# A change to a kernel

A Trainium2 kernel in raw Bass. Each change is traced through the code before it is run; then its result is given, and at the end why.

## The inputs

From the reference program:

~~~python
D_MODEL = 1024
BATCH = 1
SEQ = 256
DEPTH = 2
CHUNK = 64
Q_BLOCK = 128
MLA_HEADS = 8
MLA_NOPE = 64
MLA_ROPE = 32
MLA_V = 64
Q_LORA = 384
KV_LORA = 256
ROPE_THETA = 10000.0
SB_HEADS = 8
SB_DIM = 64
C_HEADS = 16
C_DIM = 64
LEFT_CHUNKS = 8
BAND = (LEFT_CHUNKS + 1) * CHUNK
REL_CLIP = 256
D_FF = -(-8 * D_MODEL // (3 * 256)) * 256
EVEN_IN = Q_LORA + KV_LORA + MLA_ROPE + 3 * SB_HEADS * SB_DIM
MIX_EVEN = MLA_HEADS * MLA_V + SB_HEADS * SB_DIM
MIX_ODD = C_HEADS * C_DIM
N_EVEN = (DEPTH + 1) // 2
N_ODD = DEPTH // 2
RMS_EPS = 1e-6
DEPTH_2 = 1
HEAD_DIM = 64
W_BR = D_MODEL // 2
N_BRANCH = 3
H_A = W_BR // HEAD_DIM
MOBA_BLOCK = 256
MOBA_TOPK = 3
MOBA_QCHUNK = 32
DIL_PAIRS = ((128, 1), (512, 4), (2048, 16))
N_DIL = len(DIL_PAIRS)
H_B = W_BR // HEAD_DIM
DIL_QCHUNK = 64
H_C = W_BR // HEAD_DIM
KV_C = 2
SWA_WINDOW = 128
N_BUCKETS = 32
REL_MAX_DIST = 2048
H_TOT = H_A + N_DIL * H_B + H_C
OFF_A = 0
OFF_B = H_A
OFF_C = H_A + N_DIL * H_B
EPS = 1e-6
def setup_inputs(seed=0):
    out = dict(first_inputs(seed))
    for name, value in second_inputs(seed + 1).items():
        if name != "x":
            out[name + "_2"] = value
    return out
def setup_inputs(seed=0):
    import zlib
    import numpy as np
    out = dict(_drawn_inputs(seed))
    spreads = {}
    factors = {'ev_g_cq': 8.0,
     'ev_g_ckv': 6.355,
     'od_rel_bias': 4.66,
     'ln_g_2': 8.0,
     'qk_g_2': 8.0,
     'sinks_2': 189.834,
     'rel_bias_2': 2.863}
    for name, (base, spread) in spreads.items():
        noise = np.random.default_rng([zlib.crc32(name.encode()), seed]).standard_normal(out[name].shape)
        drawn = base * np.exp(spread * noise) if base else spread * noise
        out[name] = __import__('jax').numpy.asarray(drawn.astype(out[name].dtype))
    for name, factor in factors.items():
        out[name] = (out[name] * factor).astype(out[name].dtype)
    return out
~~~

## The kernel

This version passes the check below. Parts that the changes do not touch are left out, as marked.

~~~python
import math
from contextlib import ExitStack
import numpy as np
import concourse.bass as bass
from concourse import mybir
P = 128
TB = 2
S = TB * P
D = 1024
KT = D // P
FF = 2816
FT = 256
NF = FF // FT
UNIT = 2048
RING = 3
HD = 64
MLA_QK = 96
BR = 512
# ... lines 19 to 22 left out
STICK_TOP = 30.0 * HD ** 0.5
# ... lines 24 to 31 left out
class Ordinals:
    def __init__(self):
# ... lines 34 to 36 left out
        self.pair = 0
        self.turn = 0
        self.bank = 0
# ... lines 40 to 44 left out
def build_program(nc, x, w_in0, g_cq, w_uq, g_ckv, w_ukv, w_out0, w_qkv, rel_band, w_out1, g_mix, g_ffn,
# ... lines 46 to 51 left out
    with ctx:
        def sb(name, shape, dt=f32):
            return ctx.enter_context(nc.sbuf_tensor(name, shape, dt))
        def sem(name):
            return ctx.enter_context(nc.semaphore(name))
        h = sb("h", [P, TB, D])
        uT_hi = sb("uT_hi", [P, KT, S], f32r)
        uT_lo = sb("uT_lo", [P, KT, S], f32r)
        oT_hi = sb("oT_hi", [P, KT, S], f32r)
        oT_lo = sb("oT_lo", [P, KT, S], f32r)
        w_raw = sb("w_raw", [P, RING, UNIT])
        w_hi = sb("w_hi", [P, RING, UNIT], f32r)
        w_lo = sb("w_lo", [P, RING, UNIT], f32r)
        bias = sb("bias", [P, 4, 8, S])
        qkv = sb("qkv", [P, 3, TB, BR])
        qkT = sb("qkT", [P, 4, 512])
        logit = sb("logit", [P, 3, 2, 384])
        prT = sb("prT", [P, 2, 2, 384])
        heads = sb("heads", [P, TB, 40, HD])
        square = sb("square", [P, TB, BR])
        square_flat = square[:, :, :].rearrange("p b c -> p (b c)")
        ident = sb("ident", [P, P])
        m_chunk = sb("m_chunk", [P, S])
# ... lines 75 to 89 left out
        flat_bias = bias[:, :, :, :].rearrange("p a b c -> p (a b c)")
        flat_heads = heads[:, :, :, :].rearrange("p a b c -> p (a b c)")
        flat_qkv = qkv[:, :, :, :].rearrange("p a b c -> p (a b c)")
# ... lines 93 to 99 left out
        keeps = [flat_bias[:, 768 * i:768 * i + 768].rearrange("p (j c) -> p j c", j=2) for i in range(2)]
        sticks = [flat_bias[:, 768 * i:768 * i + 768].rearrange("p (j c) -> p j c", j=2) for i in (2, 3)]
        kT_mla = flat_bias[:, 4352:6400].rearrange("p (t c) -> p t c", t=4)
        k_rot = flat_bias[:, 6400:6464].rearrange("p (b c) -> p b c", b=TB)
        cq = flat_bias[:, 6528:7296].rearrange("p (b c) -> p b c", b=TB)
        ckv = flat_bias[:, 7296:7808].rearrange("p (b c) -> p b c", b=TB)
        q_mla = flat_heads[:, 0:1536].rearrange("p (b n c) -> p b n c", b=TB, c=MLA_QK)
        k_mla = flat_heads[:, 1536:3072].rearrange("p (b n c) -> p b n c", b=TB, c=MLA_QK)
        v_mla = flat_heads[:, 3072:4096].rearrange("p (b c) -> p b c", b=TB)
        swish = flat_bias[:, 2048:5120].rearrange("p (i b c) -> p i b c", i=3, b=TB)
        branch_out = flat_logit[:, 0:1024].rearrange("p (b c) -> p b c", b=TB)
        gain_rows = flat_logit[0:GAIN_ROWS, 0:P]
# ... lines 112 to 117 stand in the diff
        dist_m = flat_heads[0:40, 384:384 + REL]
        acc = [ctx.enter_context(nc.psum_tensor(f"acc{i}", [P, 512], f32)) for i in range(4)]
        pair_ps = ctx.enter_context(nc.psum_tensor("pair_ps", [P, 2, 512], f32))
        turn_ps = ctx.enter_context(nc.psum_tensor("turn_ps", [P, 2, 512], f32))
        qkT_ps, out_ps = acc[2], acc[3][:, :]
        turn_banks = [turn_ps[:, 0, :], turn_ps[:, 1, :]]
# ... lines 124 to 128 left out
        qk_banks = [qkT_ps[:, :]] + acc_banks
# ... lines 130 to 133 left out
        def probs_of(kind, t):
            return mla_probs[t] if kind == "mla" else logit[:, t % 3, :, :]
        def out_bank(kind, t):
            return pair_banks[t % 2] if kind == "mla" or (kind == "band" and t > 3) else out_ps
# ... lines 138 to 163 left out
        qkT_read = sem("qkT_read")
# ... lines 165 to 168 left out
        keep_done = sem("keep_done")
        prT_done = sem("prT_done")
        prT_act = sem("prT_act")
        prT_dve = sem("prT_dve")
        normed = sem("normed")
# ... lines 174 to 179 stand in the diff
        gated = sem("gated")
        gate_exp = sem("gate_exp")
        tab_done = sem("tab_done")
        rel_ready = sem("rel_ready")
        rel_stored = sem("rel_stored")
# ... lines 185 to 190 left out
        def since(e, s, v):
            if isinstance(v, int) and v <= 0:
                return
            e.wait_ge(s, v)
        def key_cols(blk):
            return (slice(0, 128), slice(128, 256)) if blk == 0 else (slice(128, 384), slice(0, 256))
        def back(cols):
            return slice(S - cols.stop, S - cols.start)
        block = ctx.enter_context(nc.Block())
        @block.sync
        def _(sp):
# ... lines 202 to 204 left out
            def load(parts):
                since(sp, lo_done, n.unit - (RING - 1))
# ... lines 207 to 209 left out
            def rows(w, kt0, nkt, cols):
                return w[kt0 * P:(kt0 + nkt) * P, cols].rearrange("(k p) c -> p k c", p=P)
            def view(nkt, width):
                return w_raw[:, n.slot, 0:nkt * width].rearrange("p (k c) -> p k c", k=nkt)
            def chunk_units(w, nkt, cols, width):
                for kt0 in range(0, nkt, 4):
                    m = min(4, nkt - kt0)
                    load([(view(m, width), rows(w, kt0, m, cols))])
            def proj_units(w, order=(0, 2, 4, 6)):
                for kt0 in order:
                    load([(view(2, D), rows(w, kt0, 2, slice(0, D)))])
            def step_units(layer, c):
                for kt0 in (0, 4):
                    v = view(4, 2 * FT)
                    load([(v[:, :, 0:FT], rows(w_gate[layer], kt0, 4, bass.ds(c * FT, FT))),
                          (v[:, :, FT:2 * FT], rows(w_up[layer], kt0, 4, bass.ds(c * FT, FT)))])
# ... lines 226 to 240 left out
            def head_units(w, q0, k_off, half):
                for kt0 in (0, 4):
                    v = view(4, 512)
                    load([(v[:, :, 256 * i:256 * i + 256],
                           rows(w, kt0, 4, bass.ds(q0 + k_off * i + 256 * half, 256))) for i in range(2)])
# ... lines 246 to 273 left out
            for c0 in (6656, 7936):
                chunk_units(w_in2, KT, slice(c0, c0 + 512), 512)
            for i in range(3):
                for half in range(2):
                    c0 = 8448 + D * i + 512 * half
                    chunk_units(w_in2, KT, slice(c0, c0 + 512), 512)
# ... lines 280 to 287 left out
        def _(pool):
# ... lines 289 to 297 left out
            def windows(rows, first, width, count):
                return bass.AP(rows.tensor, first, [[1, P], [width, count], [1, S]])
# ... lines 300 to 316 left out
        def _(pe):
            n = Ordinals()
            n.h, n.fresh, n.late = 0, None, None
            mm, transpose = nc.tensor.matmul, nc.tensor.transpose
# ... lines 321 to 324 left out
            def half_unit(o, x_hi, x_lo, kts, parts, blk, first, last):
# ... lines 326 to 329 left out
                for k, kt in enumerate(kts):
# ... lines 331 to 335 left out
                    done = mm(o, xl, wh[:, k, :], start=False, stop=last and k == len(kts) - 1)
# ... lines 337 to 339 left out
            def chunk_unit(x_hi, x_lo, kts, width, first, last, between=None):
                pe.wait_ge(lo_done, n.unit + 1)
                parts = unit_parts(len(kts), width)
                for blk in range(TB):
                    if between:
                        between(blk)
                    if first:
                        since(pe, acc_read, n.chunk * 2 + (blk - 1))
                    done = half_unit(acc[blk][:, 0:width], x_hi, x_lo, kts, parts, blk, first, last)
                    if blk == 0 and last:
# ... lines 350 to 352 left out
                if last:
# ... lines 354 to 358 left out
            def proj_half(kts, blk, first, last, ahead=0):
# ... lines 360 to 363 left out
                for k, kt in enumerate(kts):
                    xh, xl = oT_hi[:, kt, tokens(blk)], oT_lo[:, kt, tokens(blk)]
                    for i, (xp, wp) in enumerate(((xh, wh), (xh, wl), (xl, wh))):
                        for half in range(2):
                            done = mm(acc[2 * blk + half][:, :], xp, wp[:, k, 512 * half:512 * half + 512],
                                      start=first and k == 0 and i == 0, stop=last and k == 1 and i == 2)
                if blk == 0 and last:
# ... lines 371 to 374 left out
            def proj_unit(kts, first, last):
                for blk in range(TB):
                    proj_half(kts, blk, first, last)
            def turn(tile, nkt, banks):
                for k in range(nkt):
                    for blk in range(TB):
                        c0 = (k % 2) * S + blk * P
                        done = transpose(banks[k // 2][:, c0:c0 + P], tile(k, blk), ident[:, :])
                    if k % 2 or k == nkt - 1:
                        done.then_inc(turned, 1)
                        n.bank = n.bank + 1
            def turn_part(norm, blk, part):
                for kt in range(4 * part, 4 * part + 4):
                    c0 = (kt % 2) * S + blk * P
                    done = transpose(stream_banks[norm][kt // 2][:, c0:c0 + P], h[:, blk, P * kt:P * kt + P], ident[:, :])
                    if blk == 1 and kt % 2:
                        done.then_inc(turned, 1)
            def turn_input():
# ... lines 393 to 395 left out
                n.fresh = n.bank
                n.bank = n.bank + 4
            def closing_unit(kt0, ahead=0, norm=None):
# ... lines 399 to 401 left out
                def piece(blk, half):
                    for k, kt in enumerate((kt0, kt0 + 1)):
                        xh, xl = oT_hi[:, kt, tokens(blk)], oT_lo[:, kt, tokens(blk)]
                        for j, (xp, wp) in enumerate(((xh, wh), (xh, wl), (xl, wh))):
                            done = mm(acc[2 * blk + half][:, :], xp, wp[:, k, 512 * half:512 * half + 512],
# ... lines 407 to 411 left out
                if norm is not None:
# ... lines 413 to 415 left out
                if norm is not None:
# ... lines 417 to 421 left out
                if norm is None:
# ... lines 423 to 429 left out
                n.fresh = n.bank
                n.bank = n.bank + 4
                n.h = added + 4
            def turn_pair(kind, t, banks=(0,)):
                qkT_ps = qk_banks[banks[t % len(banks)]]
                since(pe, qkT_read, n.turn - min(t, len(banks) - 1))
                turn_tokens(t, qkT_ps)
            def turn_tokens(t, bank):
                for i in range(4):
                    src = qkv[:, i // 2, i % 2, P * (t % 4):P * (t % 4) + P]
                    done = transpose(bank[:, P * i:P * i + P], src, ident[:, :])
                done.then_inc(qkT_done, 1)
                n.turn = n.turn + 1
            def turn_heads(tile, t, bank):
                for i in range(4):
                    done = transpose(bank[0:MLA_QK, P * i:P * i + P], tile[:, i % 2, 2 * t + i // 2, :], ident[:, :])
                done.then_inc(qkT_done, 1)
                n.turn = n.turn + 1
            def logits(kind, t, pair0, turn0):
                pe.wait_ge(qkT_read, turn0 + (t + 1))
                since(pe, logit_read, pair0 + t)
                for j in range(2):
                    if kind == "mla":
                        q, k = [tile[0:MLA_QK, t, S * j:S * j + S] for tile in (qkT, kT_mla)]
                    else:
                        q, k = [qkT[HD * j:HD * j + HD, t % 4, S * i:S * i + S] for i in range(2)]
                    mm(pair_ps[:, j, 0:128], q[:, 0:128], k[:, 0:128], start=True, stop=True)
                    done = mm(pair_ps[:, j, 128:384], q[:, 128:256], k, start=True, stop=True)
                done.then_inc(logit_done, 1)
            def turn_probs(kind, t, pair0):
                if kind == "mla" or kind == "band":
# ... lines 461 to 463 left out
                since(pe, prT_act, pair0 + t)
                since(pe, prT_dve, pair0 + t)
                for j in range(2):
                    for i in range(3):
                        done = transpose(turn_ps[:, j, P * i:P * i + P], probs_of(kind, t)[:, j, P * i:P * i + P],
                                         ident[:, :])
                done.then_inc(prT_done, 1)
            def values(kind, t, pair0):
# ... lines 472 to 494 stand in the diff
                if lag <= s < 4 + lag:
                    turn_probs(kind, s - lag, pair0)
                if lag < s:
                    values(kind, s - lag - 1, pair0)
            def group_ready(qk, copied):
                pe.wait_ge(qk_ready, qk)
                pe.wait_ge(acc_read, copied)
# ... lines 502 to 508 stand in the diff
                    for k0 in (0, 4):
# ... lines 510 to 518 stand in the diff
                        if s == 1:
                            turn_pair(kind, 3)
# ... lines 521 to 526 stand in the diff
                    for step in between[blk]:
                        step()
                chunk_unit(x_hi, x_lo, kts, width, first, last, run)
            def chunk_of(width, *between):
                for i, k0 in enumerate((0, 4)):
                    halves(uT_hi, uT_lo, range(k0, k0 + 4), width, k0 == 0, k0 == 4, between[2 * i:2 * i + 2])
            def output_piece(kt0, i, blk, halves=(0, 1), first=False, last=False):
# ... lines 534 to 537 left out
                for k, kt in enumerate((kt0, kt0 + 1)):
                    xh, xl = oT_hi[:, kt, tokens(blk)], oT_lo[:, kt, tokens(blk)]
                    for j, (xp, wp) in enumerate(((xh, wh), (xh, wl), (xl, wh))):
                        for half in halves:
                            done = mm(acc[2 * blk + half][:, :], xp, wp[:, k, 512 * half:512 * half + 512],
                                      start=first and k == 0 and j == 0, stop=last and k == 1 and j == 2)
                return done
            def band_mixer():
                pair0, turn0, copied = n.pair, n.turn, 2 * n.chunk
                def turned(t, after):
                    def run():
                        pe.wait_ge(acc_read, copied + after)
                        since(pe, qkT_read, turn0 + t)
                        turn_tokens(t, qkT_ps[:, :])
                    return run
                def logs(t):
                    return lambda: logits("band", t, pair0, turn0)
                def probs(t):
                    return lambda: turn_probs("band", t, pair0)
                def vals(t):
                    def run():
                        pe.wait_ge(acc_read, copied + (6 if t < 4 else 12))
# ... lines 560 to 570 left out
                pe.wait_ge(out_read, pair0 + 4)
                pe.wait_ge(qkT_read, turn0 + 8)
# ... lines 573 to 584 left out
                pe.wait_ge(out_read, pair0 + 6)
                output_piece(4, 2, 0)
                output_piece(4, 2, 1).then_inc(unit_used, 1)
                n.pair = pair0 + 8
                pe.wait_ge(out_read, n.pair)
                closing_unit(6, 3, FFN1)
            def first_mixer():
                def distances():
                    pe.wait_ge(consts, CONSTS)
                    pe.wait_ge(gains_set, 2)
                    mm(acc[2][0:40, 0:REL], tabT[:, :], onehot[:, :], start=True, stop=True).then_inc(tab_done, 1)
                def stick_turns(t0, copied):
                    def run():
                        pe.wait_ge(acc_read, copied)
                        if t0 == 0:
                            pe.wait_ge(rel_ready, 1)
                        else:
                            pe.wait_ge(turned_lo, n.bank)
# ... lines 603 to 614 left out
                def turn_cq():
                    pe.wait_ge(acc_read, 4)
                    pe.wait_ge(qkT_read, 2)
                    turn(lambda k, blk: cq[:, blk, P * k:P * k + P], 3, side_banks)
                def turn_ckv():
                    pe.wait_ge(acc_read, 8)
                    pe.wait_ge(qkT_read, 3)
# ... lines 622 to 632 left out
                def turn_mla(tile, t, i):
                    before = {3: 1, 4: 2, 7: 6}
                    if i in before:
                        pe.wait_ge(qkT_read, 4 + before[i])
                    turn_heads(tile, t, mla_banks[i])
                order = (4, 6, 0, 2)
                def turn_probs_and_values(t):
                    if t == 0:
                        pe.wait_ge(logit_read, 8)
                    values("mla", t, 4)
                    turn_probs("mla", t + 1, 4)
                def out_piece(i, blk, halves=(0, 1), first=False, last=False):
                    return output_piece(order[i], i, blk, halves, first, last)
# ... lines 646 to 651 left out
                pe.wait_ge(turned_lo, n.bank - 1)
                halves(oT_hi, oT_lo, range(3), 384, True, True, (none, (sb_values(0),)))
                halves(oT_hi, oT_lo, range(3), 384, True, True, ((sb_probs(2),), (sb_values(1),)))
                pe.wait_ge(turned_lo, n.bank)
# ... lines 656 to 662 left out
                pe.wait_ge(out_read, 4)
                pe.wait_ge(qkT_read, 4 + 3)
                out_piece(0, 1, first=True)
                turn_keys(1)
                logits("mla", 0, 4, 8)
# ... lines 668 to 670 left out
                logits("mla", 1, 4, 8)
                out_piece(1, 0, (0,))
                turn_keys(3)
                logits("mla", 2, 4, 8)
                out_piece(1, 0, (1,))
                pe.wait_ge(qkT_read, 12)
                turn_probs("mla", 0, 4)
                logits("mla", 3, 4, 8)
# ... lines 679 to 681 left out
                pe.wait_ge(out_read, 6)
# ... lines 683 to 685 left out
                values("mla", 3, 4)
                n.pair = 8
                pe.wait_ge(out_read, 8)
                closing_unit(2, 3, FFN0)
            def swiglu(norm):
                n0, b0 = n.written, n.bank
# ... lines 692 to 702 left out
                def turn_hidden(c):
                    pe.wait_ge(u_ready, n0 + c + 1)
                    since(pe, turned_lo, b0 + c)
                    turn(lambda k, blk: hid[:, blk, P * k:P * k + P], 2, turn_banks)
                def down(c, first, last):
                    pe.wait_ge(turned_lo, b0 + c + 1)
                    proj_unit((0, 1), first, last)
# ... lines 710 to 724 left out
                n.written, n.bank = n0 + NF, b0 + NF
                closing_unit(0, norm=norm)
            pe.wait_ge(tables, TABLES)
            transpose(acc[3][:, 0:GAIN_ROWS], gain_rows, ident[0:GAIN_ROWS, 0:GAIN_ROWS])
            transpose(acc[3][0:32, 64:104], tab, ident[0:40, 0:40]).then_inc(tables_T, 1)
# ... lines 730 to 733 left out
            swiglu(LN2)
            project((512, 512, 512))
            u0, c0, p0, t0 = n.unit, n.chunk, n.pair, n.turn
            with pe.Fori(0, 3) as g:
                n.unit, n.chunk, n.pair, n.turn = u0 + g * 6, c0 + g * 3, p0 + g * 4, t0 + g * 4
# ... lines 739 to 745 stand in the diff
                n.written += 1
                pe.wait_ge(u_ready, n.written)
                o = heads[:, :, HEAD0[i]:HEAD0[i] + 8, :].rearrange("p b n d -> p b (n d)")
                turn(lambda k, blk: o[:, blk, P * k:P * k + P], 4, turn_banks)
                for half in range(2):
                    if i or half:
                        chunk(uT_hi, uT_lo, KT, 512)
                    pe.wait_ge(turned_lo, n.bank)
# ... lines 754 to 758 left out
            pe.wait_ge(turned_lo, n.bank)
# ... lines 760 to 763 left out
            pe.wait_ge(turned_lo, n.bank)
# ... lines 765 to 767 left out
        def _(act):
# ... lines 769 to 773 left out
            small = [(ident[:, :], identity),
# ... lines 775 to 780 left out
                     (gain_rows[QK_COL:QK_COL + 6, 0:HD], qk_g), (gain_rows[QK_COL:QK_COL + 6, HD:P], qk_g),
# ... lines 782 to 784 left out
            act.add_instruction(mybir.InstLoadActFuncSet(
                name=nc.get_next_instruction_name(), engine=mybir.EngineType.Activation,
                act_func_set_id=LN_EXP_TABLES, ins=[], outs=[]))
# ... lines 788 to 791 left out
            def round_unit(ahead=2, width=UNIT):
                slot = (n.slot + ahead) % RING
                act.wait_ge(raw_full[slot], raw_target(n, ahead))
                since(act, unit_used, n.unit + ahead - (RING - 1))
                activation(w_hi[:, slot, 0:width], w_raw[:, slot, 0:width], ACT.Copy).then_inc(hi_done, 1)
            def raw_target(n, ahead):
                return n.raw_base + ((n.raw_local + ahead) // RING + 1) * 32
            def slot_step(width=UNIT, ahead_exists=True):
# ... lines 800 to 807 left out
            def split_banks(dst, kt0, nkt, banks, norm=None):
                for k0 in range(0, nkt, 2):
                    m = min(2, nkt - k0)
                    act.wait_ge(turned, n.bank + 1)
                    if norm is None:
                        done = activation(dst[:, kt0 + k0:kt0 + k0 + m, :].rearrange("p k t -> p (k t)"),
                                          banks[k0 // 2][:, 0:m * S], ACT.Copy)
                    else:
                        for k in range(k0, k0 + m):
                            c = GAIN_COL[norm] + k + (kt0 if norm not in (CQ, CKV) else 0)
                            done = activation(dst[:, kt0 + k, :], banks[k0 // 2][:, (k - k0) * S:(k - k0 + 1) * S],
                                              ACT.Copy, scale=gain_T[:, c:c + 1])
                    done.then_inc(turned_hi, 1)
                    n.bank = n.bank + 1
# ... lines 822 to 833 left out
            def stream_norm(norm, gains=None):
                gains = norm if gains is None else gains
                split_banks(uT_hi, 0, 4, stream_banks[gains], gains)
# ... lines 837 to 839 left out
                split_banks(uT_hi, 4, 4, stream_banks[gains][2:], gains)
# ... lines 841 to 861 left out
            def plain(dst, width=512):
                return lambda blk: [(dst(blk), acc[blk][:, 0:width], ACT.Copy, scale_of(blk))]
            def copy_pair(kind, t, pair0, banks=(0,)):
                qkT_ps = qk_banks[banks[t % len(banks)]]
                act.wait_ge(qkT_done, n.turn + 1)
                if kind == "last":
                    activation(qkT[:, t, 0:S], qkT_ps[:, 0:S], ACT.Copy, scale=g_now[:, 0:1])
                    activation(qkT[:, t, S:2 * S], qkT_ps[:, S:2 * S], ACT.Copy,
                               scale=g_now[:, 1:2]).then_inc(qkT_read, 1)
                else:
                    activation(qkT[:, t, :], qkT_ps[:, :], ACT.Copy).then_inc(qkT_read, 1)
                n.turn = n.turn + 1
            def keep_odds(t):
                odds, keep = logit[:, t % 3, :, :], keeps[t % 2]
                act.wait_ge(logit_read, t + 1)
                link(activation(odds, odds, ACT.Exp, scale=HD ** -0.5))
                since(act, prob_done, t - 1)
                link(activation(keep, odds, ACT.Ln, bias=1.0))
                activation(keep, keep, ACT.Exp, scale=-1.0).then_inc(keep_done, 1)
            def exponentiate(kind, t, pair0, head0):
                act.wait_ge(max_done, pair0 + (t + 1) - 4)
                pr = probs_of(kind, t)
                for blk in range(TB):
                    cols = key_cols(blk)[0]
                    for j in range(2):
                        head = slice(2 * (t % 4) + j, 2 * (t % 4) + j + 1)
                        done = activation(pr[:, j, cols], pr[:, j, cols], ACT.Exp,
                                          bias=negmax8[:, blk, head], accum_out=total8[:, blk, head])
                done.then_inc(prob_done, 1)
            def copy_probs(t, pair0):
                act.wait_ge(prT_done, pair0 + (t + 1))
                activation(prT[:, t % 2, 0, :], turn_ps[:, 0, 0:384], ACT.Copy).then_inc(prT_act, 1)
# ... lines 894 to 902 stand in the diff
                    copy_probs(s - 2, pair0)
            def project(chunks, early=0):
                s = 0
                later = None
                for done in chunks:
                    for _ in range(2):
                        if s >= early:
                            slot_step()
                        if later:
                            later()
# ... lines 913 to 924 stand in the diff
                        later()
# ... lines 926 to 936 stand in the diff
                if later:
                    later()
                n.pair = pair0 + 4
            def copy_part(blk, copies):
                copy_block(blk, copies)
                if blk == 1:
                    n.chunk = n.chunk + 1
            def heads_copy(half):
                def run(blk):
                    dst = qkv[:, 0:2, blk, 256 * half:256 * half + 256]
                    copy_part(blk, [(dst, acc[blk][:, :].rearrange("p (i c) -> p i c", i=2), ACT.Copy,
                                     scale_of(blk))])
                return run
            def v_copy(blk):
                copy_part(blk, [(qkv[:, 2, blk, :], acc[blk][:, :], ACT.Copy, scale_of(blk))])
            def turned_copy(dst, bank):
                act.wait_ge(qkT_done, n.turn + 1)
                activation(dst, bank[0:dst.shape[0], :], ACT.Copy).then_inc(qkT_read, 1)
                n.turn = n.turn + 1
            def band_mixer():
                pair0 = n.pair
                def turned(t):
                    turned_copy(qkT[:, t % 4, :], qkT_ps[:, :])
# ... lines 960 to 963 left out
                def outs(t):
                    round_outputs("band", t, pair0, 0)
# ... lines 966 to 989 left out
                outs(0)
# ... lines 991 to 993 left out
                outs(1)
# ... lines 995 to 997 left out
                outs(2)
# ... lines 999 to 1001 left out
                outs(3)
# ... lines 1003 to 1020 left out
                outs(4)
                probs(6)
                slot_step()
                outs(5)
                probs(7)
                outs(6)
                slot_step()
                outs(7)
                n.pair = pair0 + 8
                slot_step()
            def first_mixer():
                def cq_copy(blk):
                    copy_part(blk, [(cq[:, blk, :], acc[blk][:, 0:384], ACT.Copy, scale_of(blk))])
                def ckv_copy(blk):
                    copy_part(blk, [(ckv[:, blk, :], acc[blk][:, 0:256], ACT.Copy, scale_of(blk)),
                                    (k_rot[:, blk, :], acc[blk][:, 256:288], ACT.Copy, scale_of(blk))])
                def uq_copy(i):
                    def run(blk):
                        copy_part(blk, [(q_mla[:, blk, 4 * i:4 * i + 4, :].rearrange("p n c -> p (n c)"),
                                         acc[blk][:, 0:384], ACT.Copy, scale_of(blk))])
                    return run
                def ukv_copy(i):
                    def run(blk):
                        src = acc[blk][:, :].rearrange("p (n c) -> p n c", c=128)
                        copy_part(blk, [(k_mla[:, blk, 4 * i:4 * i + 4, 0:HD], src[:, :, 0:HD], ACT.Copy, scale_of(blk)),
                                        (v_mla[:, blk, 256 * i:256 * i + 256].rearrange("p (n c) -> p n c", c=HD),
                                         src[:, :, HD:128], ACT.Copy, scale_of(blk))])
# ... lines 1048 to 1152 left out
            def head_norm(i):
                since(act, summed, n.sums)
                act.wait_ge(acc_read, n.chunk * 2)
                activation(square[:, :, :], qkv[:, i, :, :], ACT.Square).then_inc(squared, 1)
                n.squares = n.squares + 1
                n.sums = n.sums + 1
            def head_root():
                act.wait_ge(summed, n.sums)
                root_of(stat[:, 0, :], stat[:, 4, :], stat[:, 2, :], HD)
# ... lines 1162 to 1168 left out
            def window_kv():
                since(act, qkT_done, n.turn)
                since(act, out_done, n.used)
                def copies(blk):
                    def four(dst, c0):
                        return (dst.rearrange("p (g r d) -> p g r d", g=2, r=4),
                                acc[blk][:, c0:c0 + 128].rearrange("p (g d) -> p g d", g=2)
                                .unsqueeze(2).broadcast_to([P, 2, 4, HD]), ACT.Copy, scale_of(blk))
                    return [four(qkv[:, 1, blk, :], 0), four(qkv[:, 2, blk, :], 128)]
# ... lines 1178 to 1181 left out
            def swiglu():
                n0, b0 = n.written, n.bank
                def gate(c):
                    act.wait_ge(unit_used, n.unit)
                    since(act, u_ready, n0 + c)
# ... lines 1187 to 1191 left out
                def split_hidden(c):
                    act.wait_ge(turned, b0 + c + 1)
                    activation(oT_hi[:, 0:2, :].rearrange("p k t -> p (k t)"), turn_ps[:, 0, :], ACT.Copy)\
# ... lines 1195 to 1216 left out
                n.written, n.bank = n0 + NF, b0 + NF
# ... lines 1218 to 1222 left out
            activation(gain_T[:, :], acc[3][:, 0:GAIN_ROWS], ACT.Copy).then_inc(gains_set, 1)
            activation(tabT[:, :], acc[3][0:32, 64:104], ACT.Copy).then_inc(gains_set, 1)
# ... lines 1225 to 1229 left out
            for group, row in enumerate((0, 2, 2, 2, 4)):
                done = activation(g_col[:, 2 * group:2 * group + 2], gain_T[:, QK_COL + row:QK_COL + row + 2], ACT.Copy)
# ... lines 1232 to 1251 left out
            n.used = n.pair
            project([copy_and_norm(0), copy_and_norm(1), copy_qkv(2)], early=1)
            u0, c0, p0, t0, local0, base0 = n.unit, n.chunk, n.pair, n.turn, n.raw_local, n.raw_base
            own0, s0, q0, r0 = own[0], n.sums, n.squares, n.roots
            with act.Fori(0, 3) as g:
                n.unit, n.chunk, n.pair, n.turn = u0 + g * 6, c0 + g * 3, p0 + g * 4, t0 + g * 4
# ... lines 1258 to 1260 left out
                project_and_attend([copy_and_norm(0), copy_and_norm(1), copy_qkv(2)], "last", g * 8, g * 2)
            n.unit, n.chunk, n.pair, n.turn = u0 + 18, c0 + 9, p0 + 12, t0 + 12
# ... lines 1263 to 1269 left out
            def swish_gate(i):
                def done():
                    if i == 0:
                        act.wait_ge(max_done, 24)
                        act.wait_ge(summed, n.sums)
                    since(act, swish_done, i)
                    copy_chunk(lambda blk: [(square[:, blk, :], acc[blk][:, :], ACT.Exp, scale_of(blk, -1)),
                                            (swish[:, i, blk, :], acc[blk][:, :], ACT.Copy, scale_of(blk))])
                    sigmoid()
                return done
            def factors(i, lo, hi):
                def run():
                    act.wait_ge(comb_d, i + 1)
                    activation(comb[:, lo:hi, :, :], comb[:, lo:hi, :, :], ACT.Exp).then_inc(comb_a, 1)
                return run
            def gate_exponentials(step):
                since(act, swish_done, 3) if step == 0 else act.wait_ge(gated, step)
                copy_chunk(lambda blk: [(square[:, blk, :], acc[blk][:, :], ACT.Exp, scale_of(blk, -1))])
# ... lines 1288 to 1294 stand in the diff
                    split_banks(oT_hi, 4 * (i % 2), 4, turn_banks)
                for half in range(2):
                    step = 2 * i + half
                    if step:
                        for _ in range(2):
                            slot_step()
                        gate_exponentials(step)
# ... lines 1302 to 1306 left out
                    copy_chunk(lambda blk: [(branch_out[:, blk, :], acc[blk][:, :], ACT.Copy, 1.0)])
# ... lines 1308 to 1312 left out
        def _(dve):
# ... lines 1314 to 1321 left out
            def split_unit(ahead=2, width=UNIT):
# ... lines 1323 to 1326 left out
            def slot_step(width=UNIT, ahead_exists=True):
# ... lines 1328 to 1330 left out
            def split_banks(hi, lo, kt0, nkt, banks, norm=None):
                for k0 in range(0, nkt, 2):
                    m = min(2, nkt - k0)
                    dve.wait_ge(turned_hi, n.bank + 1)
                    if norm is None:
                        a, b = [t[:, kt0 + k0:kt0 + k0 + m, :].rearrange("p k t -> p (k t)") for t in (lo, hi)]
                        done = v.tensor_tensor(a, banks[k0 // 2][:, 0:m * S], b.bitcast(f32), ALU.subtract)
                    else:
                        for k in range(k0, k0 + m):
                            c = GAIN_COL[norm] + k + (kt0 if norm not in (CQ, CKV) else 0)
                            done = v.scalar_tensor_tensor(
                                lo[:, kt0 + k, :], banks[k0 // 2][:, (k - k0) * S:(k - k0 + 1) * S],
                                gain_T[:, c:c + 1], hi[:, kt0 + k, :].bitcast(f32), ALU.mult, ALU.subtract)
                    done.then_inc(turned_lo, 1)
                    n.bank = n.bank + 1
# ... lines 1346 to 1352 left out
            def row_scales(norm, width, times=None):
# ... lines 1354 to 1357 left out
                if times is not None:
# ... lines 1359 to 1390 left out
            def maxima(kind, t, pair0, head0, bias_of):
                pr = probs_of(kind, t)
                dve.wait_ge(logit_done, pair0 + (t + 1))
                since(dve, prT_done, pair0 + max(t - 2, 0) if kind != "mla" else pair0)
                scale = (MLA_QK if kind == "mla" else HD) ** -0.5
                for blk in range(TB):
                    cols, mask_cols = key_cols(blk)
                    done = v.scalar_tensor_tensor(pr[:, :, cols][:, :, ::-1], pair_ps[:, :, cols][:, :, ::-1], scale,
# ... lines 1399 to 1401 left out
                for blk in range(TB):
                    done = v.tensor_reduce(negmax8[:, blk, 2 * (t % 4):2 * (t % 4) + 2], pr[:, :, key_cols(blk)[0]],
                                           op=ALU.max, axis=AX.X, negate=True)
                done.then_inc(max_done, 1)
            def stick_odds(t):
                pr = logit[:, t % 3, :, :]
                dve.wait_ge(logit_done, t + 1)
                since(dve, prT_done, t - 2)
                for blk in range(TB):
                    cols, mask_cols = key_cols(blk)
                    done = v.scalar_tensor_tensor(pr[:, :, cols], pair_ps[:, :, cols], STICK_TOP,
# ... lines 1413 to 1424 left out
            def stick_weights(t):
                pr = logit[:, t % 3, :, :]
                v.tensor_tensor(pr, pr, sticks[t % 2], ALU.mult).then_inc(prob_done, 1)
            def copy_probs(t, pair0):
                dve.wait_ge(prT_done, pair0 + (t + 1))
                v.tensor_copy(prT[:, t % 2, 1, :], turn_ps[:, 1, 0:384]).then_inc(prT_dve, 1)
            def normalise(kind, t, pair0):
                dve.wait_ge(prob_done, pair0 + (t + 1))
                link(v.reciprocal(rtotal[:, t % 2, :, :], total8[:, :, 2 * (t % 4):2 * (t % 4) + 2]))
                for blk in range(TB):
                    for j in range(2):
                        pr = probs_of(kind, t)[:, j, key_cols(blk)[0]]
                        done = v.tensor_scalar_mul(pr, pr, rtotal[:, t % 2, blk, j:j + 1])
                done.then_inc(normed, 1)
            def outputs(kind, t, pair0, kt0):
                dve.wait_ge(out_hi, pair0 + (t + 1))
# ... lines 1441 to 1448 stand in the diff
                    v.tensor_copy(total[:, :, bass.ds(head0, 8)], total8[:, :, :])
            def attention_step(kind, s, pair0, head0, bias_of):
                if s < 4:
# ... lines 1452 to 1459 stand in the diff
                    return bias[:, 2 + t // 4, 2 * (t % 4):2 * (t % 4) + 2, back(cols)]
                def tops(t):
                    maxima("band", t, pair0, None, table)
                def norm(t):
                    normalise("band", t, pair0)
                def probs(t):
                    copy_probs(t, pair0)
                def outs(t):
# ... lines 1468 to 1484 left out
                outs(0)
                probs(2)
                slot_step()
                outs(1)
                probs(3)
                outs(2)
                slot_step()
                outs(3)
# ... lines 1493 to 1506 left out
                outs(4)
                probs(6)
                slot_step()
                outs(5)
                probs(7)
                outs(6)
                slot_step()
                outs(7)
                n.pair = pair0 + 8
# ... lines 1516 to 1521 left out
                    if s in done:
                        done[s]()
            def project_and_attend(units, kind, head0=0, bias_of=None, done={}, prefetch=(UNIT,) * 6, after_unit={}):
                for s in range(6):
                    if s < units:
                        slot_step(prefetch[s])
# ... lines 1528 to 1533 stand in the diff
            def head_sums():
                n.squares = n.squares + 1
                dve.wait_ge(squared, n.squares)
                n.sums = n.sums + 1
                v.tensor_reduce(stat[:, 0, :], square[:, :, :].rearrange("p b (n d) -> p (b n) d", d=HD),
                                op=ALU.add, axis=AX.X).then_inc(summed, 1)
            def head_norm(i):
                def run():
                    dve.wait_ge(summed, n.sums)
                    sharpen(stat[:, 0, :], stat[:, 1, :], stat[:, 2, :], stat[:, 3, :], HD)
                    q = qkv[:, i, :, :].rearrange("p b (n d) -> p (b n) d", d=HD)
                    v.tensor_tensor(q, q, stat[:, 2, :].unsqueeze(2).broadcast_to([P, 16, HD]), ALU.mult)\
                        .then_inc(qk_ready, 1)
                    n.qk = n.qk + 1
                    dve.wait_ge(qk_ready, n.qk)
                return run
            n.sums, n.qk = 0, 0
# ... lines 1551 to 1556 left out
            def first_mixer():
                def key_turns():
                    x = k_rot[:, :, :].unsqueeze(2)
                    def out(t):
                        for blk in range(TB):
                            done = v.tensor_tensor(k_mla[:, blk, :, HD:MLA_QK], x[:, blk, :, :].broadcast_to([P, 8, 32]),
# ... lines 1563 to 1565 left out
                def query_turns():
                    dve.wait_ge(acc_read, 14)
                    x = q_mla[:, :, :, HD:MLA_QK]
# ... lines 1569 to 1616 left out
                maxima("mla", 0, 4, 0, mask)
                maxima("mla", 1, 4, 0, mask)
                normalise("mla", 0, 4)
                maxima("mla", 2, 4, 0, mask)
                normalise("mla", 1, 4)
                copy_probs(0, 4)
                maxima("mla", 3, 4, 0, mask)
                copy_probs(1, 4)
                normalise("mla", 2, 4)
                outputs("mla", 0, 4, 0)
                slot_step()
                copy_probs(2, 4)
                outputs("mla", 1, 4, 0)
                normalise("mla", 3, 4)
                slot_step()
                copy_probs(3, 4)
                outputs("mla", 2, 4, 0)
                outputs("mla", 3, 4, 0)
                n.pair = 8
                n.qk = 1
            def swiglu(norm):
                n0, b0, e0 = n.handed, n.bank, n.exps
                def gate(c):
# ... lines 1640 to 1647 left out
                    since(dve, turned, b0 + c)
# ... lines 1649 to 1712 left out
            def swish_gate(i):
                n.exps += 1
                dve.wait_ge(gate_exp, n.exps)
                v.tensor_tensor(swish[:, i, :, :], swish[:, i, :, :], square[:, :, :], ALU.mult)\
                    .then_inc(swish_done, 1)
# ... lines 1718 to 1720 left out
            project_and_attend(6, "last", 24, table(3), {1: head_sums, 3: lambda: swish_gate(0), 5: window_keys},
                               prefetch=(UNIT, UNIT, 1024, 1024, UNIT, UNIT), after_unit={2: head_norm(0)})
# ... lines 1723 to 1851 left out
~~~

## The check

Each version is built for the chip and then run in the instruction-level simulator with its race detector on. The run must end, and the outputs must be finite and agree with the reference within bounds. A version can fail by a data race, a semaphore race, a deadlock, NaN or inf, wrong values, a read of memory that it has not written, or a refusal by the build. The simulator fills memory that was never written with NaN and refuses most reads of bytes that still belong to an earlier tile.

## Change 1, to the kernel above

~~~diff
--- before.py
+++ after.py
@@ -112,6 +112,8 @@
         tab = flat_logit[0:40, P:P + 32]
         rot_t = flat_heads[:, 4096:4608].rearrange("p (b n c) -> p b n c", b=TB, c=32)
         m_strict = flat_heads[:, 4608:4864]
+        head_outs = [heads[:, i, 32:36, :].rearrange("p n d -> p (n d)") for i in range(2)]
+        window_outs = [flat_bias[:, 5120 + S * i:5120 + S * i + S] for i in range(2)]
         ones = flat_heads[:, 4864:5120]
         onehot = flat_heads[0:32, 1792:1792 + REL]
         rel_f = flat_heads[0:40, 0:REL]
@@ -174,6 +176,8 @@
         out_done = sem("out_done")
         out_hi = sem("out_hi")
         out_read = sem("out_read")
+        out_copied = sem("out_copied")
+        out_turned = sem("out_turned")
         proj_done = sem("proj_done")
         eps_set = sem("eps_set")
         swish_done = sem("swish_done")
@@ -472,23 +476,23 @@
                 pe.wait_ge(prT_act, pair0 + (t + 1))
                 pe.wait_ge(prT_dve, pair0 + (t + 1))
                 bank = out_bank(kind, t)
-                since(pe, out_read, pair0 + t if bank is out_ps else pair0 + t - 1)
-                for j in range(2):
-                    c0 = P * (t % 4) + HD * j
-                    v0, v1 = [(v_mla[:, blk, c0:c0 + HD] if kind == "mla" else qkv[:, 2, blk, c0:c0 + HD])
-                              for blk in range(TB)]
-                    pr = prT[:, t % 2, j, :]
-                    if kind != "last":
-                        o = bank[HD * j:HD * j + HD, 0:S]
-                        mm(o[:, 0:128], v0, pr[:, 0:128], start=True, stop=True)
-                        mm(o[:, 128:256], v0, pr[:, 128:256], start=True, stop=False)
-                        done = mm(o[:, 128:256], v1, pr[:, 256:384], start=False, stop=True)
-                        continue
-                    o0, o1 = bank[:, HD * j:HD * j + HD], bank[:, P + HD * j:P + HD * j + HD]
-                    mm(o0, pr[:, 0:128], v0, start=True, stop=True)
-                    mm(o1, pr[:, 128:256], v0, start=True, stop=False)
-                    done = mm(o1, pr[:, 256:384], v1, start=False, stop=True)
+                if kind != "last":
+                    since(pe, out_read, pair0 + t if bank is out_ps else pair0 + t - 1)
+                for blk in range(TB):
+                    for j in range(2):
+                        c0 = P * (t % 4) + HD * j
+                        v = v_mla[:, blk, c0:c0 + HD] if kind == "mla" else qkv[:, 2, blk, c0:c0 + HD]
+                        done = mm(bank[HD * j:HD * j + HD, P * blk:S], v,
+                                  prT[:, t % 2, j, S * blk:S * blk + S - P * blk],
+                                  start=blk == 0, stop=blk == 1, skip_group_check=True)
                 done.then_inc(out_done, 1)
+            def turn_outputs(t, pair0, turn0, outs):
+                pe.wait_ge(out_copied, pair0 + (t + 1) - 16)
+                pe.wait_ge(out_read, pair0 + t)
+                pe.wait_ge(qkT_read, turn0 + 4)
+                for blk in range(TB):
+                    done = transpose(qkT_ps[:, P * blk:P * blk + P], outs[t % 2][:, P * blk:P * blk + P], ident[:, :])
+                done.then_inc(out_turned, 1)
             def attention_step(kind, s, pair0, turn0, lag=1):
                 if s < 4:
                     logits(kind, s, pair0, turn0)
@@ -502,7 +506,7 @@
             def project(widths):
                 for width in widths:
                     chunk(uT_hi, uT_lo, KT, width)
-            def project_and_attend(widths, kind, qk, copied):
+            def project_and_attend(widths, kind, qk, copied, outs=head_outs):
                 pair0, turn0 = n.pair, n.turn
                 s = 0
                 for width in widths:
@@ -510,9 +514,12 @@
                         def between(blk, s=s):
                             if s == 0 and blk == 1:
                                 group_ready(qk, copied)
+                                pe.wait_ge(out_read, pair0)
                                 turn_pair(kind, 0)
                             if s == 1:
                                 turn_pair(kind, 1 + blk)
+                            if s >= 3 and blk == 1:
+                                turn_outputs(s - 3, pair0, turn0, outs)
                             if s == 5 and blk == 1:
                                 attention_step(kind, 5, pair0, turn0)
                         chunk_unit(uT_hi, uT_lo, range(k0, k0 + 4), width, k0 == 0, k0 == 4, between)
@@ -521,6 +528,7 @@
                         if s < 5:
                             attention_step(kind, s, pair0, turn0)
                         s += 1
+                turn_outputs(3, pair0, turn0, outs)
                 n.pair = pair0 + 4
             def halves(x_hi, x_lo, kts, width, first, last, between):
                 def run(blk):
@@ -739,7 +747,7 @@
                 project_and_attend((512, 512, 512), "last", g * 2 + 3, g * 6 + 36)
             n.unit, n.chunk, n.pair, n.turn = u0 + 18, c0 + 9, p0 + 12, t0 + 12
             project_and_attend((512, 512, 256), "last", 9, 54)
-            project_and_attend((512, 512, 512), "last", 11, 60)
+            project_and_attend((512, 512, 512), "last", 11, 60, window_outs)
             def merged_tile(kt0):
                 return lambda k, blk: merged[:, blk, P * (kt0 + k):P * (kt0 + k) + P]
             for i in range(3):
@@ -894,9 +902,7 @@
             def round_outputs(kind, t, pair0, kt0):
                 act.wait_ge(out_done, pair0 + (t + 1))
                 activation(oT_hi[:, kt0 + t, :], out_bank(kind, t)[:, 0:S], ACT.Copy).then_inc(out_hi, 1)
-            def attention_step(kind, s, pair0, head0, kt0=None):
-                if kt0 is not None and 3 <= s:
-                    round_outputs(kind, s - 3, pair0, kt0)
+            def attention_step(kind, s, pair0, head0):
                 if 1 <= s < 5:
                     exponentiate(kind, s - 1, pair0, head0)
                 if 2 <= s:
@@ -913,12 +919,17 @@
                         later = None
                         s += 1
                     later = done()
-            def project_and_attend(chunks, kind, head0=0, gains=None, prefetch=(UNIT,) * 6, after={}, kt0=None):
+            def project_and_attend(chunks, kind, head0=0, gains=None, prefetch=(UNIT,) * 6, after={}, outs=head_outs):
                 pair0 = n.pair
+                def copy_outputs(t):
+                    act.wait_ge(out_done, pair0 + (t + 1))
+                    activation(outs[t % 2], out_ps[:, 0:S], ACT.Copy).then_inc(out_copied, 1)
                 if kind == "last":
                     link(activation(g_now[:, :], g_col[:, bass.ds(gains, 2)], ACT.Copy))
                 later = None
                 for s in range(6):
+                    if 3 <= s:
+                        copy_outputs(s - 3)
                     if s < 2 * len(chunks):
                         slot_step(prefetch[s])
                     if later:
@@ -926,11 +937,13 @@
                     later = None
                     for t in ((0,), (1, 2))[s] if s < 2 else ():
                         copy_pair(kind, t, pair0)
-                    attention_step(kind, s, pair0, head0, kt0)
+                    attention_step(kind, s, pair0, head0)
                     if s == 1:
                         copy_pair(kind, 3, pair0)
                     if s % 2 and s < 2 * len(chunks) - 1:
                         later = chunks[s // 2]()
+                    if s == 5:
+                        copy_outputs(3)
                     if s in after:
                         after[s]()
                 later = chunks[-1]()
@@ -1288,7 +1301,7 @@
                 sigmoid()
             project_and_attend([copy_and_norm(0), swish_gate(0), window_kv], "last", 24, 6,
                                prefetch=(UNIT, UNIT, 1024, 1024, UNIT, UNIT))
-            project_and_attend([swish_gate(1), swish_gate(2), lambda: gate_exponentials(0)], "last", 32, 8,
+            project_and_attend([swish_gate(1), swish_gate(2), lambda: gate_exponentials(0)], "last", 32, 8, outs=window_outs,
                                after={3: factors(0, 1, 4), 5: lambda: split_banks(oT_hi, 0, 4, turn_banks)})
             for i in range(3):
                 if i:
@@ -1441,8 +1454,8 @@
                 v.tensor_tensor(oT_lo[:, kt0 + t, :], out_bank(kind, t)[:, 0:S],
                                 oT_hi[:, kt0 + t, :].bitcast(f32), ALU.subtract).then_inc(out_read, 1)
             def token_outputs(t, pair0, head0):
-                dve.wait_ge(out_done, pair0 + (t + 1))
-                o = out_ps[:, 0:S].rearrange("p (b n d) -> p b n d", b=TB, n=2)
+                dve.wait_ge(out_turned, pair0 + (t + 1) - 16)
+                o = qkT_ps[:, 0:S].rearrange("p (b n d) -> p b n d", b=TB, n=2)
                 v.tensor_scalar_mul(heads[:, :, bass.ds(head0 + 2 * t, 2), :], o, 1.0).then_inc(out_read, 1)
                 if t == 3:
                     v.tensor_copy(negmax[:, :, bass.ds(head0, 8)], negmax8[:, :, :])
@@ -1452,8 +1465,6 @@
                     maxima(kind, s, pair0, head0, bias_of)
                 if 1 <= s < 5:
                     copy_probs(s - 1, pair0)
-                if kind == "last" and 2 <= s:
-                    token_outputs(s - 2, pair0, head0)
             def band_mixer():
                 pair0 = n.pair
                 def table(t, cols):
@@ -1528,6 +1539,10 @@
                     if s in after_unit:
                         after_unit[s]()
                     attention_step(kind, s, n.pair, head0, bias_of)
+                    if 3 <= s:
+                        token_outputs(s - 3, n.pair, head0)
+                    if s == 5:
+                        token_outputs(3, n.pair, head0)
                     if s in done:
                         done[s]()
                 n.pair = n.pair + 4
~~~

### Trace

1. The diff, hunk by hunk.
- New views: `head_outs[i] = heads[:, i, 32:36, :]` and `window_outs[i]` at `flat_bias` 5120+256i.
- New semaphores `out_copied` and `out_turned`.
- PE `values`: "last" skips the `out_read` wait; all kinds use one four-matmul form into `bank[HD*j:HD*j+HD, P*blk:S]`.
- PE `turn_outputs`: two transposes of `outs[t%2]` into `qkT_ps` (acc[2]).
- PE `project_and_attend`: `outs` argument, a wait on `out_read >= pair0`, `turn_outputs` at s=3,4,5 and after the loop. The last call gets `window_outs`.
- ACT: the `kt0` path is dropped; `copy_outputs` copies `out_ps` (acc[3]) to `outs[t%2]` at s=3,4,5 and at the end of s=5.
- DVE: `token_outputs` reads `qkT_ps` after `out_turned`, and moves into `project_and_attend` at s=3,4,5,5.

2. Pair numbering. `first_mixer` ends with `n.pair = 8` and `band_mixer` adds 8, so the "last" groups have pair0 = 16, 20, 24 (loop), 28, 32. The target `pair0 + (t+1) - 16` runs 1..20, and each group increments `out_copied` and `out_turned` four times. The counts agree.

3. The new matmul form. blk=0 writes columns 0:256 from `prT[..., 0:256]`, blk=1 writes 128:256 from `prT[..., 256:384]`. Query block 0 gets v0 times probs 0:128. Query block 1 gets v0 times 128:256 plus v1 times 256:384, as the old non-"last" form did. Can j=1's `start=True` clear j=0's bits? The Trainium skill, "PSUM — Partial Sum Buffer", states that a first matmul clears bits only on the 32-partition quadrants it writes. j=0 covers partitions 0-63 and j=1 covers 64-127, so j=0's bits survive and blk=1 accumulates. Each output is 256 fp32 or fewer, inside one bank.

4. Layout for "last". `out_ps` now holds [(n d), tokens]. ACT copies [128, 256] to `outs`. The transpose of columns `P*blk:P*blk+P` gives [token, (n d)] at `qkT_ps[:, P*blk:]`, which is the `(b n d)` order that `token_outputs` rearranges. ACT reads PSUM and writes SBUF, PE transposes fp32 from SBUF, DVE reads one PSUM input: all legal.

5. PE order in one group, lag=1. s=2 ends with values(0). s=3: turn_outputs(0) in `between` at blk 1, then values(1). s=4: turn_outputs(1), then values(2). s=5: turn_outputs(2), then values(3). After the loop, turn_outputs(3).

6. The removed wait on `out_ps`: can values(t+1) overwrite acc[3] before ACT copies t? turn_outputs(t) stands before values(t+1) in the PE stream and waits `out_copied >= pair0+t+1-16`, which ACT's copy itself increments. For t=0, pair0=16: `out_copied >= 1`. For values(0) of the next group, turn_outputs(3) waited for copy 3. For the very first group, `pe.wait_ge(out_read, pair0)` with 16 covers the band's readers of acc[3]. ACT is the only reader left for "last", so the bank has one reader and it is waited for.

7. Reuse of `outs[t%2]`: copy(t+2) overwrites what turn_outputs(t) reads. copy(t+2) waits `out_done >= pair0+t+3`, incremented by the last matmul of values(t+2), issued after turn_outputs(t). The Trainium skill, "TensorE: Matmul & The Clock Gate", states that matmuls start and end in program order and that a transpose is a matmul. So copy(2) follows turn(0), and copy(3) follows turn(1) and turn(2). Across groups, copy(0) follows the next values(0), which is after turn(2) and turn(3). Each reuse is ordered through `out_done`.

8. Sharing acc[2]. turn_outputs waits `qkT_read >= turn0+4`, all four ACT copies of this group's turned pairs. It waits `out_read >= pair0+t`, so DVE has read turn t-1. The next group's `turn_pair(kind, 0)` follows `out_read >= pair0`, the previous group's token_outputs(3). ACT's reads of acc[2] come after `qkT_done`, hence after that DVE read. No two engines meet on the bank. After the last group, the printed `chunk_unit` writes only acc[0] and acc[1]; other users of acc[2] there, if any, are in lines left out.

9. Aliasing of `head_outs`. `heads[:, i, 32:36]` is flat 2048:2304 and 4608:4864, the latter equal to `m_strict`, a stick-breaking mask of the first layer, long before these groups. The groups that use `head_outs` write heads 0..31, disjoint from 32:36. The last group writes heads 32..39 and uses `window_outs`. Its token_outputs(0), writing 32:34, waits `out_turned >= 17`, which follows turn(3) of the group at 28 in PE order. token_outputs(1) covers 34:36 later still.

10. Aliasing of `window_outs`: flat 5120:5632. `swish` ends at 5120, so it is clear. One bias slab is 8×256 = 2048 elements, so 5120:5632 is `bias[:, 2, 4:6, :]`. The last group uses `table(3)` or another slab; the printed `table(3)` belongs to head0=24, and the last call's table is left out. `swish` (2048:5120) already overwrites slab 1 and half of slab 2 from the group at 28 onward, and swish_gate(2) fills 4096:5120 during the last group, so slabs 1 and 2 are treated as free there. The DMA refills of `bias` are in lines left out.

11. Deadlock, s=3. PE turn(0) needs ACT copy(0), first in ACT's s=3, which needs values(0) from PE s=2. ACT's s=2 work needs `max_done` of t=1 and `prT_done` of t=0, produced in PE s=1 and DVE s=1. DVE s=3 runs maxima(3), which needs logits(3), issued by PE after the chunk unit holding turn(0). turn(0) needs only `out_read >= pair0`, already met. token_outputs(0) follows, then turn(1) in PE s=4 proceeds.

12. Deadlock, s=5 and the boundary. PE turn(2) needs copy(2), first in ACT s=5, and token_outputs(1) from DVE s=4, which needs turn(1). PE's `lo_done` wait at s=5 is for a unit split two steps ahead, at s=3. ACT copy(3) needs values(3) in PE's s=5 blk 1. That unit is k0=4, not `first`, so it has no `acc_read` wait. PE turn(3) needs copy(3) and token_outputs(2); neither depends on `chunks[-1]`, which ACT runs afterwards. DVE token_outputs(3) needs turn(3) and precedes `done[5]`, whose waits are on ACT work that follows copy(3). In the last group ACT's `after[5]` `split_banks` now stands after copy(3) and waits on `turned`, from a PE `turn` that follows turn(3). The order is consistent, with no cycle.

13. Moved `negmax` and `total` copies at t=3. They follow `out_turned` for t=3, hence values(3), the probs copy and exponentiate(3), so `total8` is complete. The next group's maxima come later on DVE and rewrite `negmax8` only behind DVE's own wait on `logit_read`, and its exponentiate waits on `max_done`. ACT's `window_kv` and `copy_qkv(2)` rewrite `qkv[:, 2]` after copy(3), which waited for values(3). The placement at the end of s=5 matches the old one.

14. Weighing. No printed line shows a fault. The riskiest new access is the transpose into acc[2] and its reuse by the next `turn_pair`, closed by `pe.wait_ge(out_read, pair0 + t)` and `pe.wait_ge(out_read, pair0)`. The overwrite of acc[3] is closed by the `out_copied` wait. The open points are the unseen use of `bias[:, 2, 4:6]` and of acc[2] after the last group. The forecast is that the version passes.

Verdict before the run: it passes the check (chance of passing: 77 in 100).

### Result

The version passed the check. It also gave the right result on a Trainium2 chip.

## Why change 1 passed

A near version failed with a data race:

~~~text
PsumBankConflict: PSUM bank conflict (core 0): DVE READ(acc3) and the earlier PE WRITE(acc3) both use PSUM bank 3, partitions 0-31, and nothing orders them: the earlier instruction is PE instruction #3148 and engine DVE is only synchronized with PE instructions through #3145.
Prior Instruction I-2838 :  PE Matmult out=[dt.float32@acc3_set+128:[[512, 64], [1, 128]]] in=[dt.float32@prT_set+1024:[[1536, 128], [1, 128]], dt.float32@qkv_set+2688:[[3072, 128], [1, 64]]] start_tensor_calc=False stop_tensor_calc=True tile_size=(128, 64) tile_position=(0, 0) 
[cut]
~~~

From that version to this one:

~~~diff
--- before.py
+++ after.py
@@ -487,9 +487,10 @@
                                   start=blk == 0, stop=blk == 1, skip_group_check=True)
                 done.then_inc(out_done, 1)
-            def turn_outputs(t, pair0, outs):
+            def turn_outputs(t, pair0, turn0, outs):
                 pe.wait_ge(out_copied, pair0 + (t + 1) - 16)
                 pe.wait_ge(out_read, pair0 + t)
+                pe.wait_ge(qkT_read, turn0 + 4)
                 for blk in range(TB):
-                    done = transpose(out_ps[:, S + P * blk:S + P * blk + P], outs[t % 2][:, P * blk:P * blk + P], ident[:, :])
+                    done = transpose(qkT_ps[:, P * blk:P * blk + P], outs[t % 2][:, P * blk:P * blk + P], ident[:, :])
                 done.then_inc(out_turned, 1)
             def attention_step(kind, s, pair0, turn0, lag=1):
@@ -514,9 +515,10 @@
                             if s == 0 and blk == 1:
                                 group_ready(qk, copied)
+                                pe.wait_ge(out_read, pair0)
                                 turn_pair(kind, 0)
                             if s == 1:
                                 turn_pair(kind, 1 + blk)
                             if s >= 3 and blk == 1:
-                                turn_outputs(s - 3, pair0, outs)
+                                turn_outputs(s - 3, pair0, turn0, outs)
                             if s == 5 and blk == 1:
                                 attention_step(kind, 5, pair0, turn0)
@@ -527,5 +529,5 @@
                             attention_step(kind, s, pair0, turn0)
                         s += 1
-                turn_outputs(3, pair0, outs)
+                turn_outputs(3, pair0, turn0, outs)
                 n.pair = pair0 + 4
             def halves(x_hi, x_lo, kts, width, first, last, between):
@@ -1454,5 +1456,5 @@
             def token_outputs(t, pair0, head0):
                 dve.wait_ge(out_turned, pair0 + (t + 1) - 16)
-                o = out_ps[:, S:2 * S].rearrange("p (b n d) -> p b n d", b=TB, n=2)
+                o = qkT_ps[:, 0:S].rearrange("p (b n d) -> p b n d", b=TB, n=2)
                 v.tensor_scalar_mul(heads[:, :, bass.ds(head0 + 2 * t, 2), :], o, 1.0).then_inc(out_read, 1)
                 if t == 3:
~~~

The weak spot is the wait dropped from `values`: for "last", `if kind != "last":` skips `out_read`, so nothing orders values(t+1), writing acc[3], against DVE's `token_outputs(t)`. It holds because DVE reads `qkT_ps[:, 0:S]` (acc[2]) instead. ACT, the remaining reader of acc[3], is covered by the `out_copied` wait in `turn_outputs`. On acc[2], `pe.wait_ge(qkT_read, turn0 + 4)` and `pe.wait_ge(out_read, pair0 + t)` keep the transposes of `turn_outputs` away from ACT and DVE, and `pe.wait_ge(out_read, pair0)` holds the next group's `turn_pair(kind, 0)` until DVE has read the last turn.

The near version turned into `out_ps[:, S + P * blk:...]`, and DVE read `out_ps[:, S:2 * S]`: columns 256:512 of the bank whose columns 0:256 `values` writes. The message's matmul is values(1), blk=1, j=0: `prT_set+1024` is 768+256, `qkv_set+2688` is 2048+512+128, `start_tensor_calc=False`. The DVE read is likely token_outputs(0). At s=3 it follows copy_probs(2), whose `prT_done` wait covers PE only through turn_probs(2), likely #3145; #3148 is then the third matmul of values(1).

The rule comes from the Trainium skill, "PSUM — Partial Sum Buffer", and the message agrees: two engines on one bank and quadrant collide even at disjoint columns, so the guard is by bank, not address. No chip run of the near version is shown (not run).

The trace in hindsight. Steps 6 and 8 decided it: acc[3] keeps ACT as its single reader, and every use of acc[2] inside the groups has a wait. The trace never states that token_outputs(t) is unordered against values(t+1) and is safe through the separate bank alone.

Step 11 is false at "turn(0) needs only `out_read >= pair0`": `turn_outputs` has three waits, adding `out_copied` and `qkT_read >= turn0 + 4`. The last is met by ACT's `copy_pair(kind, 3, pair0)` at s=1, so no cycle arises.

Steps 2, 8, 10 and 12 rested partly on left-out lines (mixer order, later acc[2] users, the last bias table, `window_keys`). The pass and the chip run settle the doubts on `bias[:, 2, 4:6]` and acc[2] for these inputs.

To carry over. When a change drops a PE wait on a PSUM reader or gives a transpose a new PSUM home, list every engine that touches that bank and the matmul that follows the last increment the reader waited for. Free columns of a bank that PE keeps writing are no safe home on the same quadrant unless those writes are ordered, by a wait for example, against the other engine's access.
